# A change to a kernel

A Trainium2 kernel in Tile for eight cores. Each change is traced through the code before it is run; then its result is given, and at the end why.

## The inputs

From the reference program:

~~~python
D_MODEL = 1024
BATCH = 1
SEQ = 128
DEPTH = 1
DEC_BATCH = 1
DEC_SEQ = 1024
PAST_LEN = 128
GRID_W = 64
N_FOURIER_GROUPS = 4
FOURIER_GROUP = D_MODEL // 8
D_FOURIER = N_FOURIER_GROUPS * FOURIER_GROUP
N_HEADS = 8
QK_NOPE = D_MODEL // 16
QK_ROPE = D_MODEL // 32
V_DIM = D_MODEL // 16
Q_RANK = D_MODEL // 4
KV_RANK = D_MODEL // 8
D_ATTN = N_HEADS * V_DIM
ROPE_THETA = 10000.0
EPS = 1e-6
Q_BLOCK = 128
SPLITS = (D_FOURIER, D_FOURIER, Q_RANK, KV_RANK, QK_ROPE, D_ATTN, D_MODEL, D_MODEL)
D_IN = 2 * D_FOURIER + Q_RANK + KV_RANK + QK_ROPE + D_ATTN + 2 * D_MODEL
kernel_name = 'fnet_mla_gated_hybrid_dit_step'
_drawn_inputs = setup_float32
def setup_float32(seed: int = 0) -> dict:
    key = jax.random.key(0)
    ks = jax.random.split(key, 20)
    f32 = jnp.float32
    def nrm(k, shape, scale=1.0):
        return jax.random.normal(k, shape, dtype=f32) * scale
    return {
        'x_prompt': nrm(ks[0], (BATCH, SEQ, D_MODEL)),
        'x_sample': nrm(ks[1], (DEC_BATCH, DEC_SEQ, D_MODEL)),
        'cache_ckv': nrm(ks[2], (DEC_BATCH, DEPTH, PAST_LEN, KV_RANK)),
        'cache_krope': nrm(ks[3], (DEC_BATCH, DEPTH, PAST_LEN, QK_ROPE)),
        'c': nrm(ks[4], (DEC_BATCH, D_MODEL)),
        'c_ctx': nrm(ks[5], (D_MODEL,)),
        'w_ada': nrm(ks[6], (DEPTH, D_MODEL, 3 * D_MODEL), 0.5 * D_MODEL ** -0.5),
        'b_ada': nrm(ks[7], (DEPTH, 3 * D_MODEL), 0.02),
        'w_in': nrm(ks[8], (DEPTH, D_MODEL, D_IN), D_MODEL ** -0.5),
        'q_norm_g': 1.0 + nrm(ks[9], (DEPTH, Q_RANK), 0.02),
        'w_uq': nrm(ks[10], (DEPTH, Q_RANK, N_HEADS * (QK_NOPE + QK_ROPE)), Q_RANK ** -0.5),
        'kv_norm_g': 1.0 + nrm(ks[11], (DEPTH, KV_RANK), 0.02),
        'w_ukv': nrm(ks[12], (DEPTH, KV_RANK, N_HEADS * (QK_NOPE + V_DIM)), KV_RANK ** -0.5),
        'w_f_out': nrm(ks[13], (DEPTH, D_FOURIER, D_MODEL), D_FOURIER ** -0.5),
        'w_a_out': nrm(ks[14], (DEPTH, D_ATTN, D_MODEL), D_ATTN ** -0.5),
        'w_out': nrm(ks[15], (DEPTH, D_MODEL, D_MODEL), D_MODEL ** -0.5),
        'final_norm_g': 1.0 + nrm(ks[16], (D_MODEL,), 0.02),
    }
def setup_float32(seed=0):
    import zlib
    import numpy as np
    out = dict(_drawn_inputs(seed))
    spreads = {}
    factors = {'cache_ckv': 8.0,
     'cache_krope': 8.0,
     'q_norm_g': 8.0,
     'w_uq': 3.951,
     'final_norm_g': 2.857}
    for name, (base, spread) in spreads.items():
        noise = np.random.default_rng([zlib.crc32(name.encode()), seed]).standard_normal(out[name].shape)
        drawn = base * np.exp(spread * noise) if base else spread * noise
        out[name] = __import__('jax').numpy.asarray(drawn.astype(out[name].dtype))
    for name, factor in factors.items():
        out[name] = (out[name] * factor).astype(out[name].dtype)
    return out
def setup_inputs():
    return {k: jnp.asarray(v).astype(jnp.bfloat16) for k, v in setup_float32(0).items()}
~~~

## The kernel

This version passes the check below.

~~~python
import numpy as np
import concourse.bass as bass
import concourse.tile as tile
from concourse import mybir
from concourse.libnrt import PhysicalAddress
from concourse.kernels.custom_comms.operand import get_peer_info
ALLC = ("core_a", "core_b", "hbm")
G = [list(range(8))]
F32 = mybir.dt.float32
F16 = mybir.dt.float16
BF = mybir.dt.bfloat16
AF = mybir.ActivationFunctionType
ALU = mybir.AluOpType
EPS = 1e-6
QSCALE = 96.0 ** -0.5
def input_shard_spec():
    return {
        "x_prompt": (None, ALLC, None),
        "x_sample": (None, ALLC, None),
        "w_ada": (None, None, ALLC),
        "b_ada": (None, ALLC),
        "w_ukv": (None, None, ("core_a", "core_b")),
    }
def _tables():
    f16 = np.float16
    ident = np.eye(128)
    a = np.arange(128)
    ang = 2 * np.pi * np.outer(a, a) / 128
    til = np.zeros((128, 128))
    for (d, c0, g) in ((0, 8, -1.0), (8, 0, 1.0), (16, 24, -1.0), (24, 16, 1.0)):
        for i in range(8):
            til[96 + c0 + i, d + i] = g
    cst = np.concatenate([ident, til, np.cos(ang), np.sin(ang)], 1).astype(f16)
    n = np.arange(1024)
    row, col = n // 64, n % 64
    inv = 10000.0 ** (-np.arange(0, 16, 2) / 16)
    ar, ac = row[:, None] * inv, col[:, None] * inv
    an = np.concatenate([ar, ar, ac, ac], -1)
    cos, sin = np.cos(an).T, np.sin(an).T
    rope = np.zeros((8, 128, 144), np.float32)
    for r in range(8):
        for p in range(2):
            t = 128 * r + 2 * np.arange(64) + p
            c0 = p * 64
            rope[r, 0:32, c0:c0 + 64] = cos[:, t]
            rope[r, 32:64, c0:c0 + 64] = sin[:, t]
        rope[r, 0:32, 128:144] = 1.0
        rope[r, 64:128] = rope[r, 0:64] * QSCALE
    loc = np.concatenate([2 * np.arange(64), 2 * np.arange(64) + 1])
    seq = np.zeros((2, 128, 2, 4, 512), f16)
    pr = np.zeros((2, 128, 2, 64), f16)
    tp = np.arange(128)
    for p in range(2):
        k = 2 * np.arange(512) + p
        for r in range(4):
            th = 2 * np.pi * ((np.outer(128 * r + loc, k)) % 1024) / 1024
            seq[p, :, 0, r] = np.cos(th)
            seq[p, :, 1, r] = -np.sin(th)
        kp = 2 * np.arange(64) + p
        th = 2 * np.pi * (np.outer(tp, kp) % 128) / 128
        pr[p, :, 0] = np.cos(th)
        pr[p, :, 1] = -np.sin(th)
    sg = np.ones((8, 128, 1), np.float32)
    sg[1::2] = -1.0
    sel = np.zeros((8, 128, 8), np.float32)
    for r in range(8):
        sel[r, :, r] = 1.0
    rs = np.concatenate([rope, sg, sel], 2)
    tab = np.concatenate([pr.reshape(2, 128, 128), seq.reshape(2, 128, 4096)], 2)
    return cst, rs, tab
def _chip(arm):
    base = arm.logical - arm.logical % 8
    cores = [PhysicalAddress(arm.pa.node_id, arm.pa.rid, pnc) for pnc in range(8)]
    return arm.logical % 8, {q.to_logical() - base: q for q in cores}
def kernel(tc, ins, outs):
    nc = tc.nc
    cst_n, rs_n, tab_n = _tables()
    cst_d = nc.inline_tensor(cst_n, name="cst_tab")
    rs_d = nc.inline_tensor(rs_n, name="rope_tab")
    tab_d = nc.inline_tensor(tab_n, name="seq_tab")
    V, A, P, T = nc.vector, nc.scalar, nc.gpsimd, nc.tensor
    from contextlib import ExitStack
    with ExitStack() as st:
        sb = st.enter_context(tc.sbuf_pool(name="sb", bufs=1))
        wk = st.enter_context(tc.sbuf_pool(name="wk", bufs=2))
        pmm = st.enter_context(tc.psum_pool(name="pmm", bufs=2))
        psm = st.enter_context(tc.psum_pool(name="psm", bufs=3))
        pst = st.enter_context(tc.psum_pool(name="pst", bufs=2))
        po = st.enter_context(tc.psum_pool(name="po", bufs=1))
        st.enter_context(tc.manual_schedule())
        def mm(dt=F32, n=512):
            return pmm.tile([128, n], dt, name="mm", tag="mm")
        def m2(dt=F32, n=512):
            return psm.tile([128, n], dt, name="m2", tag="ps")
        def pi(ap):
            return ap.rearrange("q (p i) -> q p i", p=2)
        def ip(ap):
            return ap.rearrange("q (i p) -> q p i", p=2)
        modA = sb.tile([128, 8, 6], F32, name="modA")
        ckvA = sb.tile([128, 8, 144], F16, name="ckvA")
        K = [sb.tile([128, 8, 144], F16, name=f"K{a}") for a in range(2)]
        Kc = [sb.tile([128, 128], F16, name=f"Kc{a}") for a in range(2)]
        Qs = sb.tile([128, 2, 8, 64], F16, name="Qs")
        Qp = sb.tile([128, 2, 8, 8], F16, name="Qp")
        uR = sb.tile([128, 8, 144], BF, name="uR")
        XR = sb.tile([128, 8, 144], BF, name="XR")
        H = sb.tile([128, 2, 8, 160], F16, name="H")
        Mr = sb.tile([128, 8, 144], BF, name="Mr")
        yA = [sb.tile([128, 8, 256], BF, name=f"yA{h}") for h in range(4)]
        yP = sb.tile([128, 8, 129], F32, name="yP")
        xpA = sb.tile([16, 8, 128], BF, name="xpA")
        mgpA = sb.tile([128, 8, 8, 16], BF, name="mgpA")
        hT = H[:, 0]
        cc = st.enter_context(tc.collective(replica_groups=G, shared_outs=[xpA[:], modA[:], ckvA[:], K[0][0:96], K[1][0:96], Qs[0:96], Qp[0:96], uR[:], XR[:], H[:, 1], Mr[:], mgpA[:], *[t[:] for t in yA], yP[:]], sems=18))
        S = list(cc.sems)
        def gather(out, in_, pat, a2a=False):
            s = S.pop(0)
            inc = cc.remote_dma_broadcast_einops(out, in_, remote_sem=s, **({"rearrange": pat} if a2a else {"repeat": pat}))
            cc.wait_inc(s, inc, acquire=[out])
        def to_peer(out, in_):
            s = S.pop(0)
            for arm in tc.SwitchCoreId([mybir.EngineType.Pool], n=128):
                r, chip = _chip(arm)
                i = get_peer_info(arm.pa, chip[r ^ 1])
                cc.remote_dma(out, in_, remote_sem=s, pid=i.peer_pid, routing_id=i.peer_routing_id, dma_engine_mask=i.peer_dma_mask)
                cc.wait_inc(s, bin(i.peer_dma_mask).count("1"), acquire=[out])
        def to_root(first, pairs):
            ss_ = [S.pop(0) for _ in range(1 + len(pairs))]
            for arm in tc.SwitchCoreId([mybir.EngineType.Pool], n=128):
                r, chip = _chip(arm)
                i = get_peer_info(arm.pa, chip[0])
                mask = {n: bin(get_peer_info(q, chip[0]).peer_dma_mask).count("1") for n, q in chip.items()}
                for k, (s, (out, in_)) in enumerate(zip(ss_, [first] + pairs)):
                    if r or k == 0:
                        cc.remote_dma(out[:, r, :], in_, remote_sem=s, pid=i.peer_pid, routing_id=i.peer_routing_id, dma_engine_mask=i.peer_dma_mask)
                    if r == 0:
                        cc.wait_inc(s, sum(c for n, c in mask.items() if n or k == 0), acquire=[out])
        hist = []
        def sync_dep(a, b):
            tc.add_manual_dep(a.ins, b.ins.name, mybir.DependencyInfo(mybir.DependencyClass.Sync, mybir.DependencyReason.DATA), reason="pace")
        def load(out, in_, lag=2, after=None):
            d = nc.sync.dma_start(out=out, in_=in_)
            if lag and len(hist) >= lag:
                sync_dep(d, hist[-lag])
            if after is not None:
                sync_dep(d, after)
            hist.append(d)
        winv = ins["w_in"][0].rearrange("(k p) n -> p k n", p=128)
        def wtile(name, n, tag=None):
            return sb.tile([128, 8, n], BF, name=name, tag=tag or name)
        xt = sb.tile([128, 1024], BF, name="xt")
        xp = sb.tile([128, 128], BF, name="xp")
        cs = sb.tile([128, 2, 8], BF, name="cs")
        wada = sb.tile([128, 8, 384], BF, name="wada", tag="wada")
        bada = sb.tile([128, 3], BF, name="bada")
        cst = sb.tile([128, 512], F16, name="cst")
        nc.scalar.dma_start(out=cs[:, 0, :], in_=ins["c"][0].rearrange("(p k) -> p k", k=8))
        nc.scalar.dma_start(out=cs[:, 1, :], in_=ins["c_ctx"].rearrange("(p k) -> p k", k=8))
        A.preload_act_table_set("natural_log_exp_and_others")
        wadav = ins["w_ada"][0].rearrange("(p k) n -> p k n", k=8)
        nc.sync.dma_start(out=wada[:, 0:4, :], in_=wadav[:, 0:4, :])
        nc.sync.dma_start(out=xp[:], in_=ins["x_prompt"][0].rearrange("t (k d) -> (t k) d", k=8))
        nc.sync.dma_start(out=xt[:], in_=ins["x_sample"][0])
        nc.sync.dma_start(out=wada[:, 4:8, :], in_=wadav[:, 4:8, :])
        nc.sync.dma_start(out=bada[:], in_=ins["b_ada"][0].rearrange("(i m) -> m i", i=3))
        nc.sync.dma_start(out=cst[:, 0:256], in_=cst_d[:, 0:256])
        ident, dftc = cst[:, 0:128], cst[:, 256:512]
        wlr = wtile("wlr", 416)
        load(wlr[:, 0:4, :], winv[:, 0:4, 1024:1440], 0)
        pid = nc.sync.partition_id()
        par = nc.sync.snap(pid % 2)
        onc = sb.tile([128, 2, 128], BF, name="onc")
        wrm = sb.tile([128, 512], BF, name="wrm")
        epsT = sb.tile([128, 1], F32, name="epsT")
        ss = sb.tile([128, 2], F32, name="ss")
        nm = sb.tile([128, 2, 5], F16, name="nm")
        Vt = sb.tile([128, 10, 2, 65], BF, name="Vt")
        V.memset(wrm[:], 1.0)
        V.memset(epsT[:], EPS)
        blk = sb.tile([128, 128], F32, name="blk")
        P.memset(blk[:], 1.0)
        for base, a, b in ((0, -8, 1), (7, 8, -1)):
            P.affine_select(blk[:].rearrange("p (g i) -> p g i", i=8), blk[:].rearrange("p (g i) -> p g i", i=8), pattern=[[a, 16], [0, 8]], compare_op=ALU.is_ge, fill=0.0, base=base, channel_multiplier=b)
        P.memset(H[:, 0, :, 144:160], 0.0)
        P.memset(yP[:], 0.0)
        def warm(n):
            pw_ = po.tile([128, 512], F32, name="pwarm", tag="pr")
            for _ in range(n):
                T.matmul(pw_[:], wrm[:, 0:128], wrm[:], start=True, stop=True)
        warm(8)
        ex = sb.tile([128, 2, 8], F32, name="ex")
        A.activation(ex[:], cs[:], AF.Exp, scale=-1.0)
        V.tensor_scalar(ex[:], ex[:], 1.0, None, ALU.add)
        V.reciprocal(ex[:], ex[:])
        sc16 = sb.tile([128, 8, 2], F16, name="sc16")
        V.tensor_tensor(sc16[:].rearrange("p k c -> p c k"), ex[:], cs[:], ALU.mult)
        V.memset(onc[:, 0], 1.0 / 128)
        V.memset(onc[:, 1], 1.0 / 256)
        V.memset(nm[:], 0.0)
        P.memset(Vt[:, :, :, 64:65], 1.0)
        one2 = 2.0 ** -7 * (1 + 0x3C00 / 2.0 ** 23)
        def rows(t, v):
            ap = t[96:97] if v else t[96:128]
            if len(ap.shape) > 2:
                ap = ap.rearrange("p r c -> p (r c)") if len(ap.shape) == 3 else ap.rearrange("p a r c -> p (a r c)")
            P.memset(ap.bitcast(F32), one2 if v else 0.0)
        for t in (Qs, Qp, K[0], Kc[0], K[1], Kc[1]):
            rows(t, 0)
        for t in (K[0], Kc[0], K[1], Kc[1]):
            rows(t, 1)
        junk = sb.tile([128, 1024], BF, name="junk")
        rs = sb.tile([128, 2], F32, name="rs")
        A.activation(junk[:, 0:128], xp[:], AF.Square, accum_out=ss[:, 1:2])
        A.activation(junk[:], xt[:], AF.Square, accum_out=ss[:, 0:1])
        rsa = A.activation(rs[:, 0:1], ss[:, 0:1], AF.Ln, scale=1.0 / 1024, bias=epsT[:])
        A.activation(rs[:, 0:1], rs[:, 0:1], AF.Exp, scale=-0.5)
        xhp = sb.tile([128, 128], F16, name="xhp")
        pss = pst.tile([128, 512], F32, name="pss", tag="s2")
        T.matmul(pss[:, 0:1], blk[:], ss[:, 1:2], start=True, stop=True)
        A.activation(rs[:, 1:2], pss[:, 0:1], AF.Ln, scale=1.0 / 1024, bias=epsT[:])
        A.activation(rs[:, 1:2], rs[:, 1:2], AF.Exp, scale=-0.5)
        pa = mm()
        for kh in range(2):
            for i in range(3):
                for k in range(4 * kh, 4 * kh + 4):
                    T.matmul(pa[:, 2 * i:2 * i + 2], wada[:, k, i * 128:(i + 1) * 128], sc16[:, k, :], start=(k == 0 and i == 0), stop=(k == 7), skip_group_check=True)
            if kh == 0:
                warm(1)
        mods = sb.tile([128, 3, 2], F32, name="mods")
        madd = V.tensor_tensor(mods[:], pa[:, 0:6].rearrange("p (i c) -> p i c", c=2), bada[:].unsqueeze(2).broadcast_to([128, 3, 2]), ALU.add)
        gather(modA[:], mods[:].rearrange("p i c -> p (i c)"), "R p f -> S p R f")
        xh = sb.tile([128, 1024], F16, name="xh", tag="xh")
        for h in range(2):
            V.tensor_scalar(xh[:, 512 * h:512 * h + 512], xt[:, 512 * h:512 * h + 512], rs[:, 0:1], None, ALU.mult)
        rs_t = sb.tile([128, 153], F32, name="rs_t")
        load(wlr[:, 4:8, :], winv[:, 4:8, 1024:1440], 0, rsa)
        load(rs_t[:], rs_d[bass.ds(pid, 1)].rearrange("a p c -> (a p) c"), 0)
        rope, sg, sel = rs_t[:, 0:144], rs_t[:, 144:145], rs_t[:, 145:153]
        kg = sb.tile([128, 3], BF, name="kg")
        nc.sync.dma_start(out=kg[:, 0:1], in_=ins["kv_norm_g"][0].rearrange("(k p) -> p k", p=128))
        nc.sync.dma_start(out=kg[:, 1:3], in_=ins["q_norm_g"][0].rearrange("(k p) -> p k", p=128))
        wu = wtile("wu", 512)
        def load_w(t, c0, lag=2, step=None, after=None, hs=(0, 1)):
            for h in hs:
                if step is None:
                    src = winv[:, :, c0 + 256 * h:c0 + 256 * h + 256]
                else:
                    src = winv[:, :, bass.ds(nc.sync.snap(par * step + c0 + 256 * h), 256)]
                load(t[:, :, 256 * h:256 * h + 256], src, lag, after)
        load_w(wu, 0, 0, None, None, (0,))
        wuq = sb.tile([128, 2, 8, 96], BF, name="wuq", tag="wuq")
        load(wuq[:], ins["w_uq"][0].rearrange("(k p) (h e) -> p k h e", p=128, h=8), 0)
        wz = wtile("wz", 512)
        wg = [wtile(f"wg{i}", 512) for i in range(2)]
        load_w(wz, 512, 0, 928, None, (0,))
        cch = sb.tile([128, 160], BF, name="cch")
        nc.sync.dma_start(out=cch[:, 0:128], in_=ins["cache_ckv"][0, 0])
        nc.sync.dma_start(out=cch[:, 128:160], in_=ins["cache_krope"][0, 0])
        wukv = sb.tile([128, 2, 128], BF, name="wukv")
        nc.sync.dma_start(out=wukv[:], in_=ins["w_ukv"][0].rearrange("p (a e) -> p a e", a=2))
        nc.sync.dma_start(out=cst[:, 256:512], in_=cst_d[:, 256:512])
        tab = sb.tile([128, 4224], F16, name="tab")
        tabv = tab_d[bass.ds(par, 1)].rearrange("a p c -> (a p) c")
        prt = tab[:, 0:128].rearrange("p (a b) -> p a b", a=2)
        seq = tab[:, 128:4224].rearrange("p (a b c) -> p a b c", a=2, b=4)
        wfa = sb.tile([128, 4, 1024], BF, name="wfa")
        def load_fa(name):
            nc.sync.dma_start(out=wfa[:], in_=ins[name][0].rearrange("(k p) n -> p k n", p=128))
        gB = sb.tile([128, 1024], BF, name="gB", tag="wada")
        wop = sb.tile([128, 8, 128], BF, name="wop", tag="wlr")
        xps = sb.tile([16, 8, 128], BF, name="xps", tag="wuq")
        xpc = sb.tile([128, 128], BF, name="xpc")
        gPo = sb.tile([128, 128], BF, name="gPo")
        wo = sb.tile([128, 8, 1024], BF, name="wo")
        wov = ins["w_out"][0].rearrange("(k p) n -> p k n", p=128)
        pts = []
        for h in range(2):
            pt = mm(F16, 512)
            pv = pt[:].rearrange("p (k c) -> p k c", k=4)
            pts.append(pv)
            for k in range(4):
                d0 = (2 * k + h) * 128
                T.transpose(pv[:, k, :], xh[:, d0:d0 + 128], ident)
        ptp = pst.tile([128, 1024], F16, name="ptp", tag="s2")
        V.tensor_scalar(xhp[:], xp[:], rs[:, 1:2], None, ALU.mult)
        T.transpose(ptp[:, 0:128], xhp[:], ident)
        warm(4)
        mv = modA[:].rearrange("p r (i c) -> p (r i) c", c=2)
        sc1 = sb.tile([128, 8, 2], F32, name="sc1")
        V.tensor_scalar(sc1[:], mv[:, 8:16, :], 1.0, None, ALU.add)
        tpm = sb.tile([128, 8, 16], F32, name="tpm", tag="tpm")
        V.tensor_tensor(tpm[:], ptp[:, 0:128].rearrange("q (t k) -> q k t", k=8), sc1[:, :, 1:2].broadcast_to([128, 8, 16]), ALU.mult)
        V.tensor_tensor(hT[:, :, 128:144].rearrange("q k (p i) -> q k p i", p=2), tpm[:].rearrange("q k (i p) -> q k p i", p=2),
                        mv[:, 0:8, 1:2].unsqueeze(3).broadcast_to([128, 8, 2, 8]), ALU.add)
        for kk in range(8):
            pv = pts[kk % 2][:, kk // 2]
            if kk % 2 == 0:
                hv = V.tensor_scalar(pi(hT[:, kk, 0:128]), ip(pv), sc1[:, kk, 0:1], mv[:, kk, 0:1], ALU.mult, ALU.add)
            else:
                A.activation(pi(hT[:, kk, 0:128]), ip(pv), AF.Identity, scale=sc1[:, kk, 0:1], bias=mv[:, kk, 0:1])
        gBc = sb.tile([128, 8, 128], F16, name="gBc", tag="gBc")
        gRow = sb.tile([128, 1024], F16, name="gRow", tag="xh")
        def g_bc(h):
            P.tensor_scalar(gBc[:, 4 * h:4 * h + 4], mv[:, 16 + 4 * h:20 + 4 * h, 0:1].broadcast_to([128, 4, 128]), 0.5, None, ALU.mult)
        g_bc(0)
        to_peer(H[:, 1], H[:, 0])
        g_bc(1)
        wr = sb.tile([128, 2, 8, 128], BF, name="wr")
        for (d, s) in ((104, 64), (120, 80)):
            P.tensor_copy(wr[:, :, :, d:d + 8], wuq[:, :, :, s:s + 8])
        kgf = sb.tile([128, 3], F32, name="kgf")
        wkv = sb.tile([128, 2, 2, 64], BF, name="wkv")
        wk_ap = wkv[:, 0].rearrange("c a e -> c (a e)")
        wv_ap = wkv[:, 1].rearrange("c a e -> c (a e)")
        c16 = sb.tile([128, 160], F16, name="c16")
        cT = sb.tile([128, 128], F16, name="cT")
        pl = m2()
        pk = m2()
        KO = (1, 0, 3, 2, 5, 4, 7, 6)
        for k in KO:
            for g, c0 in ((0, 256), (1, 0), (2, 128)):
                T.matmul(pl[:, 144 * g:144 * g + 144], wlr[:, k, c0:c0 + 128], hT[:, k, 0:144], start=(k == 1 and g == 0), stop=(k == 6), skip_group_check=True)
        for k in KO:
            T.matmul(pk[:, 0:144], wlr[:, k, 288:416], hT[:, k, 0:144], start=(k == 1), stop=(k == 6))
        sq = sb.tile([128, 432], BF, name="sq")
        A.activation(sq[:, 144:432], pl[:, 144:432], AF.Square)
        A.activation(sq[:, 0:144], pl[:, 0:144], AF.Square)
        krs = sb.tile([32, 144], F16, name="krs")
        kr0 = sb.tile([128, 144], F16, name="kr0", tag="kr0")
        kt1 = sb.tile([32, 144], F32, name="kt1")
        kt2 = sb.tile([32, 144], F32, name="kt2")
        V.tensor_copy(kr0[96:128], pk[96:128, 0:144])
        V.tensor_copy(kgf[:], kg[:])
        V.tensor_tensor(kt1[:], pk[96:128, 0:144], rope[0:32, :], ALU.mult)
        uS = sb.tile([128, 4, 2, 144], BF, name="uS")
        def u_part(h):
            pu = mm()
            for t in range(2):
                g = 2 * h + t
                for k in range(8):
                    T.matmul(pu[:, t * 144:(t + 1) * 144], wu[:, k, g * 128:(g + 1) * 128], hT[:, k, 0:144], start=(k == 0), stop=(k == 7))
            return pu
        def u_evac(h, pu):
            A.copy(uS[:, 2 * h:2 * h + 2, 0, :], pu[:, 0:288].rearrange("p (a c) -> p a c", a=2))
            P.tensor_copy(uS[:, 2 * h:2 * h + 2, 1, :], uS[:, 2 * h:2 * h + 2, 0, :])
        pn = pst.tile([128, 512], F32, name="pn", tag="s2")
        pn2 = m2()
        pr_ = pst.tile([128, 512], F32, name="pr_", tag="s2")
        T.matmul(pn[:, 144:288], onc[:, 1], sq[:, 144:288], start=True, stop=False)
        T.matmul(pn[:, 144:288], onc[:, 1], sq[:, 288:432], start=False, stop=True)
        T.matmul(pn2[:, 0:144], onc[:, 0], sq[:, 0:144], start=True, stop=True)
        pu0 = u_part(0)
        T.matmul(pr_[0:32, 0:144], cst[96:128, 128:160], kr0[96:128], start=True, stop=True)
        rl = sb.tile([128, 288], F32, name="rl", tag="rl")
        A.activation(rl[:, 144:288], pn[:, 144:288], AF.Ln, bias=epsT[:])
        A.activation(rl[:, 144:288], rl[:, 144:288], AF.Exp, scale=-0.5)
        A.activation(rl[:, 0:144], pn2[:, 0:144], AF.Ln, bias=epsT[:])
        A.activation(rl[:, 0:144], rl[:, 0:144], AF.Exp, scale=-0.5)
        for (d, s) in ((96, 72), (112, 88)):
            A.activation(wr[:, :, :, d:d + 8], wuq[:, :, :, s:s + 8], AF.Copy, scale=-1.0)
        u_evac(0, pu0)
        A.preload_act_table_set("exp_and_others")
        ckvn = sb.tile([128, 144], F16, name="ckvn")
        cqn = sb.tile([128, 2, 144], F16, name="cqn")
        for t in range(2):
            V.scalar_tensor_tensor(cqn[:, t, :], pl[:, 144 * (t + 1):144 * (t + 2)], kgf[:, t + 1:t + 2], rl[:, 144:288], ALU.mult, ALU.mult)
        for h in range(2):
            V.tensor_copy(wr[:, :, 4 * h:4 * h + 4, 0:96], wuq[:, :, 4 * h:4 * h + 4, :])
        kvn = V.scalar_tensor_tensor(ckvn[:], pl[:, 0:144], kgf[:, 0:1], rl[:, 0:144], ALU.mult, ALU.mult)
        V.tensor_tensor(kt2[:], pr_[0:32, 0:144], rope[32:64, :], ALU.mult)
        krl = V.tensor_tensor(krs[:], kt1[:], kt2[:], ALU.add)
        gather(ckvA[:], ckvn[:], "R q c -> S q R c")
        gather(K[0][64:96], krs[:], "R q c -> S q R c")
        gather(K[1][64:96], krs[:], "R q c -> S q R c")
        load_w(wz, 512, 0, 928, krl, (1,))
        qs = sb.tile([96, 8, 2, 64], F16, name="qs")
        qsp = sb.tile([96, 8, 2, 8], F16, name="qsp")
        def sp(ap):
            return ap[:, :, 0:128].rearrange("q a (p i) -> q a p i", p=2)
        def prm(ap):
            return ap[:, :, 128:144].rearrange("q a (p i) -> q a p i", p=2)
        pqs = []
        for j in range(4):
            pq = mm() if j == 0 else (pst.tile([128, 512], F32, name="pq", tag="s2") if j < 3 else m2())
            for a in range(2):
                for k in range(2):
                    T.matmul(pq[:, a * 144:(a + 1) * 144], wr[:, k, 2 * j + a, :], cqn[:, k, :], start=(k == 0), stop=(k == 1))
            pqs.append(pq[:, 0:288].rearrange("p (a c) -> p a c", a=2))
        pgr = []
        for h in range(2):
            pg = m2()
            for k in range(4):
                T.matmul(pg[:, k * 128:(k + 1) * 128], gBc[:, 4 * h + k, :], ident, start=True, stop=True)
            pgr.append(pg)
        qts = [sb.tile([128, 2, 144], F16, name=f"qt{j}") for j in range(4)]
        qt2 = [sb.tile([96, 2, 144], F16, name=f"qu{j}") for j in range(4)]
        def q_mult(j):
            V.tensor_tensor(qts[j][64:128], pqs[j][64:128], rope[64:128, :].unsqueeze(1).broadcast_to([64, 2, 144]), ALU.mult)
        qlast = [None]
        def q_rest(j):
            qo = qs[:, 2 * j:2 * j + 2].rearrange("q p a i -> q a p i")
            qpo = qsp[:, 2 * j:2 * j + 2].rearrange("q p a i -> q a p i")
            (A.copy, P.tensor_copy, A.copy, V.tensor_copy)[j](qt2[j][64:96], qts[j][96:128])
            A.activation(qo[0:64], sp(pqs[j][0:64]), AF.Copy, scale=QSCALE)
            A.activation(qpo[0:64], prm(pqs[j][0:64]), AF.Copy, scale=QSCALE)
            qlast[:] = [V.tensor_tensor(qo[64:96], sp(qts[j][64:96]), sp(qt2[j][64:96]), ALU.add)]
            P.tensor_tensor(qpo[64:96], prm(qts[j][64:96]), prm(qt2[j][64:96]), ALU.add)
        q_mult(0)
        for j in range(4):
            if j < 3:
                q_mult(j + 1)
            q_rest(j)
            if j == 2:
                P.tensor_copy(c16[:], cch[:])
        load_w(wu, 0, 0, None, qlast[0], (1,))
        load_w(wg[0], 1952, 0, 1024, qlast[0], (0,))
        load(xps[:], ins["x_prompt"][0].rearrange("t (s c) -> t s c", s=8), 0)
        load_w(wg[0], 1952, 3, 1024, None, (1,))
        load_w(wg[1], 2464, 2, 1024)
        for (c0, c1) in ((0, 2176), (2176, 4224)):
            load(tab[:, c0:c1], tabv[:, c0:c1])
        with tc.If(par == 0) as cmp:
            load_fa("w_f_out")
        with cmp.Else():
            load_fa("w_a_out")
        for h in range(4):
            load(wo[:, 2 * h:2 * h + 2, :], wov[:, 2 * h:2 * h + 2, :])
        load(wop[:], ins["w_out"][0].rearrange("(k p) (r n) -> r p k n", p=128, r=8)[bass.ds(pid, 1)].rearrange("a p k n -> (a p) k n"))
        load(gPo[:], ins["final_norm_g"].rearrange("(r n) -> r n", r=8)[bass.ds(pid, 1)].broadcast_to([128, 128]))
        load(gB[:], ins["final_norm_g"][:].unsqueeze(0).broadcast_to([128, 1024]))
        gather(Qs[0:96], qs[:], "R q S a i -> S q a R i", a2a=True)
        gather(Qp[0:96], qsp[:], "R q S a i -> S q a R i", a2a=True)
        gPc = sb.tile([128, 8], F32, name="gPc")
        gps = sb.tile([128, 1], F32, name="gps")
        sz = sb.tile([128, 4, 2, 144], BF, name="sz")
        tg = sb.tile([128, 8, 2, 144], F16, name="tg")
        hx = [H[:, :, k, 0:144] for k in range(8)]
        def fillers():
            for g in range(4):
                pz = mm()
                for k in range(8):
                    T.matmul(pz[:, 0:288], wz[:, k, g * 128:(g + 1) * 128], hx[k], start=(k == 0), stop=(k == 7))
                tz = wk.tile([128, 288], F32, name="tz")
                A.activation(tz[:], pz[:, 0:288], AF.Tanh, scale=0.5)
                zc = wk.tile([128, 288], BF, name="zc")
                A.copy(zc[:], pz[:, 0:288])
                P.tensor_scalar(tz[:], tz[:], 1.0, None, ALU.add)
                P.tensor_tensor(sz[:, g].rearrange("p o c -> p (o c)"), tz[:], zc[:], ALU.mult)
                yield
            for g in range(8):
                pg = mm()
                for k in range(8):
                    T.matmul(pg[:, 0:288], wg[g // 4][:, k, (g % 4) * 128:(g % 4 + 1) * 128], hx[k], start=(k == 0), stop=(k == 7))
                A.activation(tg[:, g].rearrange("p o c -> p (o c)"), pg[:, 0:288], AF.Tanh, scale=0.5)
                yield
        fl = fillers()
        def fill(n=1):
            for _ in range(n):
                next(fl, None)
        V.tensor_copy(wkv[:].rearrange("c t a e -> c a t e"), wukv[:].rearrange("c a (t e) -> c a t e", t=2))
        cp = sb.tile([128, 8, 8, 2], F16, name="cp")
        V.tensor_copy(cp[:], ckvA[:, :, 128:144].rearrange("c r (p i) -> c r i p", p=2))
        V.tensor_copy(gRow[:, 512:1024], pgr[1][:])
        ckf = ckvA[:].rearrange("c r i -> c (r i)")
        def k_mm(n):
            pkk = m2() if n else pst.tile([128, 512], F32, name="pkk", tag="s2")
            T.matmul(pkk[:, 0:384], wk_ap, ckf[:, n * 384:(n + 1) * 384], start=True, stop=True)
            return pkk
        def k_ev(n, pkk):
            for a in range(2):
                dst, src = K[a][0:64].rearrange("c r i -> c (r i)")[:, n * 384:(n + 1) * 384], pkk[64 * a:64 * a + 64, 0:384]
                (A.copy if n == 1 else V.tensor_copy)(dst, src)
        fill(1)
        A.copy(gRow[:, 0:512], pgr[0][:])
        fill(1)
        kb0 = k_mm(0)
        pc = po.tile([128, 256], F16, name="pc", tag="pr")
        T.transpose(pc[:, 0:128], c16[:, 0:128], ident)
        T.transpose(pc[0:32, 128:256], c16[:, 128:160], ident)
        V.tensor_copy(cT[:], pc[:, 0:128])
        for a in range(2):
            A.copy(Kc[a][64:96, :], pc[0:32, 128:256])
        k_ev(0, kb0)
        k_ev(1, k_mm(1))
        pkc = m2()
        T.matmul(pkc[:, 0:128], wk_ap, cT[:], start=True, stop=True)
        V.tensor_copy(Kc[0][0:64, :], pkc[0:64, 0:128])
        V.tensor_copy(Kc[1][0:64, :], pkc[64:128, 0:128])
        fill(1)
        k_ev(2, k_mm(2))
        kp = [sb.tile([128, 8, 8, 2], F16, name=f"kp{a}") for a in range(2)]
        for a in range(2):
            V.tensor_copy(kp[a][:], K[a][:, :, 128:144].rearrange("c r (p i) -> c r i p", p=2))
        vs = [ckvA[:, r, 0:128] for r in range(8)] + [cT[:], cp[:].rearrange("c r i p -> c (r i p)")]
        for n in range(0, 10, 4):
            pvv = pst.tile([128, 512], F32, name="pvv", tag="s2") if n < 8 else po.tile([128, 512], F32, name="pvv", tag="pr")
            m = min(4, 10 - n)
            for t in range(m):
                T.matmul(pvv[:, t * 128:(t + 1) * 128], vs[n + t], wv_ap, start=True, stop=True)
            (V.tensor_copy if n == 4 else A.copy)(Vt[:, n:n + m, :, 0:64], pvv[:, 0:m * 128].rearrange("p (t a e) -> p t a e", t=m, a=2))
        fill(1)
        Xs = sb.tile([128, 8, 144], BF, name="Xs")
        Xv = Xs[:].rearrange("c (i b) (o t) -> c i b o t", b=2, o=2)
        on = sb.tile([128, 4, 2, 64], F16, name="on")
        onp = sb.tile([64, 2, 64], F16, name="onp")
        QA = [Qs[:, a].rearrange("q r i -> q (r i)") for a in range(2)]
        QP = [Qp[:, a].rearrange("q r i -> q (r i)") for a in range(2)]
        mxs = sb.tile([128, 2, 4, 3], F32, name="mxs")
        KP = [kp[a][:].rearrange("c r i p -> c (r i p)") for a in range(2)]
        UN = [(a, f) for a in range(2) for f in range(2)]
        AX = mybir.AxisListType.X
        def max_step(u, s):
            a, f = UN[u]
            ps = m2()
            if s == 0:
                for t in range(2):
                    q0 = (2 * f + t) * 128
                    T.matmul(ps[:, t * 128:(t + 1) * 128], QA[a][:, q0:q0 + 128], Kc[a][:], start=True, stop=True)
                if f == 0:
                    T.matmul(ps[0:64, 256:384], QP[a][:], KP[a], start=True, stop=True)
                V.tensor_reduce(mxs[:, a, 2 * f:2 * f + 2, 2:3], ps[:, 0:256].rearrange("p (t k) -> p t k", t=2), AX, ALU.max)
                if f == 0:
                    V.tensor_reduce(nm[0:64, a, 4:5], ps[0:64, 256:384], AX, ALU.max, negate=True)
            else:
                t, n = 2 * f + (s - 1) // 2, (s - 1) % 2
                T.matmul(ps[:], QA[a][:, t * 128:(t + 1) * 128], K[a][:, 4 * n:4 * n + 4, 0:128], start=True, stop=True)
                V.tensor_reduce(mxs[:, a, t, n:n + 1], ps[:], AX, ALU.max)
                if s == 4:
                    V.tensor_reduce(nm[:, a, 2 * f:2 * f + 2], mxs[:, a, 2 * f:2 * f + 2, :], AX, ALU.max, negate=True)
        def row(u):
            a, f = UN[u]
            prow = m2(F16, 384)
            for t in range(2):
                T.transpose(prow[0:1, t * 128:(t + 1) * 128], nm[:, a, 2 * f + t:2 * f + t + 1], ident)
            if f == 0:
                T.transpose(prow[0:1, 256:384], nm[:, a, 4:5], ident)
            A.copy(QA[a][96:97, 256 * f:256 * f + 256], prow[0:1, 0:256])
            if f == 0:
                A.copy(QP[a][96:97], prow[0:1, 256:320])
        pov = [None, None]
        pes = {}
        def s_step(u, s):
            a, f = UN[u]
            if f == 0 and s == 0:
                pov[a] = po.tile([128, 5, 65], F32, name="pov", tag="pr")
            pe = wk.tile([128, 512], BF, name="pe", bufs=4)
            s2 = pst.tile([128, 512], F32, name="s2", tag="s2")
            q = QA[a][:, 256 * f:256 * f + 256]
            if s < 4:
                n = 512
                for j in range(2):
                    T.matmul(s2[:, 256 * j:256 * j + 256], K[a][:, 2 * s + j, 0:128], q, start=True, stop=True)
            else:
                n = 256 if f else 320
                T.matmul(s2[:, 0:256], Kc[a][:], q, start=True, stop=True)
                if f == 0:
                    T.matmul(s2[:, 256:320], KP[a], QP[a], start=True, stop=True)
            A.activation(pe[:, 0:n], s2[:, 0:n], AF.Exp)
            pes[u, s] = pe
        def p_v(u, s):
            a, f = UN[u]
            pe = pes.pop((u, s))
            for j in range(2 if s < 4 else 1):
                kt = 2 * s + j
                for t in range(2):
                    T.matmul(pov[a][:, 2 * f + t, :], pe[:, 256 * j + t * 128:256 * j + (t + 1) * 128], Vt[:, kt, a, :], start=(u % 2 == 0 and kt == 0 and t == 0), stop=(kt == 8), skip_group_check=True)
            if s == 4 and f == 0:
                T.matmul(pov[a][0:64, 4, :], pe[:, 256:320], Vt[:, 9, a, :], start=False, stop=True, skip_group_check=True)
        def norm_o(a):
            rc = wk.tile([128, 5], F32, name="rc")
            p_ = pov[a]
            V.reciprocal(rc[:, 0:4].unsqueeze(2), p_[:, 0:4, 64:65])
            V.reciprocal(rc[0:64, 4:5], p_[0:64, 4, 64:65])
            V.scalar_tensor_tensor(on[:, :, a, :], p_[:, 0:4, 0:64], 0.5, rc[:, 0:4].unsqueeze(2).broadcast_to([128, 4, 64]), ALU.mult, ALU.mult)
            V.tensor_scalar(onp[:, a, :], p_[0:64, 4, 0:64], rc[0:64, 4:5], 0.5, ALU.mult, ALU.mult)
        uc = sb.tile([128, 4, 128], F16, name="uc", tag="rl")
        up = sb.tile([128, 8, 8, 2], F16, name="up")
        ud = sb.tile([128, 5, 256], F16, name="ud")
        def dft_c(n, m):
            pd = mm()
            for t in range(m):
                l = uc[:, n + t] if n + t < 4 else up[:].rearrange("c r i p -> c (r i p)")
                T.matmul(pd[:, t * 256:(t + 1) * 256], l, dftc, start=True, stop=True)
            V.tensor_copy(ud[:, n:n + m, :], pd[:, 0:m * 256].rearrange("p (t f) -> p t f", t=m))
        wog = sb.tile([128, 8, 1024], BF, name="wog")
        def w_gate(k):
            V.tensor_tensor(wog[:, k, :], wo[:, k, :], gRow[:], ALU.mult)
        scl = 0.5 / float(np.sqrt(1024 * 128.0))
        pfs = []
        def pf_part(cs2):
            if cs2 == 0:
                pfs.append(m2())
            for r in range(4):
                T.matmul(pfs[0][:], ud[:, r, cs2 * 128:(cs2 + 1) * 128], seq[:, cs2, r, :], start=(cs2 == 0 and r == 0), stop=(cs2 == 1 and r == 3))
        def pf_out():
            A.activation(Xv[:, :, 0, :, 0:64], pfs[0][:].rearrange("c (i o t) -> c i o t", i=4, o=2), AF.Copy, scale=scl)
            pfp = m2()
            for cs2 in range(2):
                T.matmul(pfp[:, 0:64], ud[:, 4, cs2 * 128:(cs2 + 1) * 128], prt[:, cs2, :], start=(cs2 == 0), stop=(cs2 == 1))
            A.activation(Xv[:, :, 0, :, 64:72], pfp[:, 0:64].rearrange("c (i o t) -> c i o t", i=4, o=2), AF.Copy, scale=0.5 / 128.0)
        steps = [(u, s) for u in range(4) for s in range(5)]
        EX, LAG, PV = {}, 7, 2
        for i in range(21 + LAG + PV):
            if i in (6, 21):
                row((i - 6) // 5)
            if i < 20:
                max_step(*steps[i])
            elif i < 23:
                dft_c(*((0, 2), (2, 2), (4, 1))[i - 20])
            elif i == 27:
                fill()
            elif i in (24, 25):
                pf_part(i - 24)
            elif i == 26:
                pf_out()
            if i == 1:
                u_evac(1, u_part(1))
            if i == 1:
                gather(uR[:], uS[:].rearrange("c g p i -> c (g p) i"), "R c S i -> S c R i", a2a=True)
                gather(xpA[:], xps[:], "R t S c -> S t R c", a2a=True)
                for r in range(8):
                    load(xpc[16 * r:16 * r + 16, :], xpA[:, r, :], 0)
            if i == 4:
                P.tensor_tensor(gPc[:], mv[:, 16:24, 1], sel, ALU.mult)
                P.tensor_scalar(gPc[:], gPc[:], 0.5, None, ALU.mult)
            if i in (3, 5, 20):
                fill()
            if i == 8:
                P.tensor_scalar(uc[:], uR[:, 4:8, 0:128], sg[:, 0:1], None, ALU.mult)
                P.tensor_tensor(uc[:], uc[:], uR[:, 0:4, 0:128], ALU.add)
                P.tensor_copy(up[:], uR[:, :, 128:144].rearrange("c r (p i) -> c r i p", p=2))
            if i == 22:
                V.tensor_reduce(gps[:], gPc[:], AX, ALU.add)
            if 20 < i < 29:
                w_gate(i - 21)
            if i in (11, 16):
                row((i - 6) // 5)
            if 0 <= i - LAG < 20:
                s_step(*steps[i - LAG])
            j = i - LAG - PV - (i > 18)
            if i != 19 and 0 <= j < 20:
                p_v(*steps[j])
                if j == 9:
                    norm_o(0)
        norm_o(1)
        fill(1)
        pA = m2(F16, 576)
        for t in range(4):
            T.transpose(pA[:, t * 128:(t + 1) * 128], on[:, t].rearrange("q a e -> q (a e)"), ident)
        T.transpose(pA[:, 512:576], onp[:].rearrange("q a e -> q (a e)"), ident[0:64, 0:64])
        pAs = pA[:, 0:512].rearrange("c (i o t) -> c i o t", i=4, o=2)
        pAp = pA[:, 512:576].rearrange("c (i o t) -> c i o t", i=4, o=2)
        for o in range(2):
            V.tensor_copy(Xv[:, :, 1, o, 0:64], pAs[:, :, 1 - o, :])
            V.tensor_copy(Xv[:, :, 1, o, 64:72], pAp[:, :, 1 - o, :])
        gather(XR[:], Xs[:], "R c S i -> S c R i", a2a=True)
        fill(100)
        A.preload_act_table_set("natural_log_exp_and_others")
        Xm = sb.tile([128, 4, 2, 144], BF, name="Xm")
        M = sb.tile([128, 2, 8, 144], BF, name="M")
        mg = sb.tile([128, 8, 128], BF, name="mg")
        mgp = sb.tile([128, 8, 16], BF, name="mgp")
        def mg_add(k):
            V.tensor_tensor(mg[:, k:k + 2].rearrange("c k (i p) -> c k p i", p=2), M[:, 0, k:k + 2, 0:128].rearrange("c k (p i) -> c k p i", p=2),
                            Mr[:, k:k + 2, 0:128].rearrange("c k (p i) -> c k p i", p=2), ALU.add)
        def mgp_add(k):
            P.tensor_tensor(mgp[:, k:k + 4], M[:, 0, k:k + 4, 128:144], Mr[:, k:k + 4, 128:144], ALU.add)
        for o in range(2):
            for c0, n, t0 in ((0, 64, 0), (128, 8, 64)):
                V.tensor_tensor(Xm[:, :, o, c0:c0 + 2 * n].rearrange("c g (p i) -> c g p i", p=2),
                                XR[:, :, o * 72 + t0:o * 72 + t0 + n].rearrange("c (g p) i -> c g p i", p=2),
                                sz[:, :, o, c0:c0 + 2 * n].rearrange("c g (p i) -> c g p i", p=2), ALU.mult)
        for n in range(8):
            py = mm() if n % 2 else pst.tile([128, 512], F32, name="py", tag="s2")
            for k in range(4):
                T.matmul(py[:, 0:288], wfa[:, k, n * 128:(n + 1) * 128], Xm[:, k].rearrange("c o t -> c (o t)"), start=(k == 0), stop=(k == 3))
            V.scalar_tensor_tensor(M[:, :, n, :], tg[:, n], 1.0, py[:, 0:288].rearrange("p (o c) -> p o c", o=2), ALU.add, ALU.mult)
            if n % 4 == 3:
                to_peer(Mr[:, n - 3:n + 1], M[:, 1, n - 3:n + 1])
            if n == 6:
                mg_add(0)
        pws = [m2(), m2(), m2()]
        PW = [pws[0][:], pws[1][:, 0:256], pws[2][:, 0:256]]
        WC = ((0, 512), (512, 768), (768, 1024))
        for h in range(3):
            T.matmul(PW[h], ident, xt[:, WC[h][0]:WC[h][1]], start=True, stop=False)
        mgp_add(0)
        mg_add(2)
        mgp_add(4)
        mg_add(4)
        mg_add(6)
        gather(mgpA[:].rearrange("q r k t -> q r (k t)"), mgp[:].rearrange("q k t -> q (k t)"), "R q c -> S q R c")
        s3 = sb.tile([128, 4], F32, name="s3")
        r3 = sb.tile([128, 4], F32, name="r3")
        pp = po.tile([128, 8, 16], F32, name="pp", tag="pr")
        def w_main(kh, h, k0=None, k1=None):
            for k in range(4 * kh if k0 is None else k0, 4 * kh + 4 if k1 is None else k1):
                T.matmul(PW[h], mg[:, k, :], wog[:, k, WC[h][0]:WC[h][1]], start=False, stop=(k == 7))
        ppx = pst.tile([128, 512], F32, name="ppx", tag="s2")
        oT = sb.tile([128, 128], F16, name="oT", tag="kr0")
        zp = sb.tile([128, 129], F32, name="zp", tag="tpm")
        yt = sb.tile([128, 1024], BF, name="yt", tag="gBc")
        ys = [yt[:, 256 * h:256 * h + 256] for h in range(4)]
        for h in range(3):
            w_main(0, h)
        T.matmul(ppx[:, 0:128], ident, xpc[:], start=True, stop=False)
        w_main(1, 0)
        for k in range(8):
            T.matmul(pp[:], wop[:, k, :], mgpA[:, :, k, :], start=(k == 0), stop=(k == 7))
        V.tensor_scalar(oT[:].rearrange("q (r i p) -> q r p i", r=8, p=2), pp[:].rearrange("q r (p i) -> q r p i", p=2), gps[:], None, ALU.mult)
        w_main(1, 1)
        T.matmul(ppx[:, 0:128], oT[:], ident, start=False, stop=True)
        w_main(1, 2)
        A.activation(junk[:, 0:512], PW[0], AF.Square, accum_out=s3[:, 0:1])
        A.activation(junk[:, 768:1024], PW[1], AF.Square, accum_out=s3[:, 2:3])
        V.tensor_scalar(r3[:, 0:1], s3[:, 0:1], 1.0 / 1024, EPS, ALU.mult, ALU.add)
        V.tensor_tensor(zp[:, 0:128], ppx[:, 0:128], gPo[:], ALU.mult)
        V.scalar_tensor_tensor(r3[:, 0:1], s3[:, 2:3], 1.0 / 1024, r3[:, 0:1], ALU.mult, ALU.add)
        A.activation(junk[:, 512:640], ppx[:, 0:128], AF.Square, accum_out=zp[:, 128:129])
        A.activation(junk[:, 640:896], PW[2], AF.Square, accum_out=s3[:, 1:2])
        A.activation(r3[:, 1:2], s3[:, 1:2], AF.Ln, scale=1.0 / 1024, bias=r3[:, 0:1])
        A.activation(r3[:, 1:2], r3[:, 1:2], AF.Exp, scale=-0.5)
        pso = mm(F16, 256)
        T.transpose(pso[:, 0:128], cp[:].rearrange("c r i p -> c (r i p)"), ident)
        T.transpose(pso[:, 128:160], kp[0][64:96].rearrange("c r i p -> c (r i p)"), ident[64:96, 64:96])
        sto = sb.tile([128, 160], BF, name="sto")
        V.tensor_copy(sto[:], pso[:, 0:160])
        nc.sync.dma_start(out=outs[2][0, 0], in_=sto[:, 0:128])
        nc.sync.dma_start(out=outs[3][0, 0], in_=sto[:, 128:160])
        for h in range(4):
            src = PW[0][:, 256 * h:256 * h + 256] if h < 2 else PW[h - 1]
            V.scalar_tensor_tensor(ys[h], src, r3[:, 1:2], gB[:, 256 * h:256 * h + 256], ALU.mult, ALU.mult)
        to_root((yP[:], zp[:]), [(yA[h][:], ys[h]) for h in range(4)])
        A.activation(junk[:, 0:8], yP[:, :, 128:129].rearrange("t r o -> t (r o)"), AF.Copy, accum_out=r3[:, 2:3])
        A.activation(r3[:, 3:4], r3[:, 2:3], AF.Ln, scale=1.0 / 1024, bias=epsT[:])
        A.activation(r3[:, 3:4], r3[:, 3:4], AF.Exp, scale=-0.5)
        jv, yv = junk[:].rearrange("t (r d) -> t r d", r=8), yP[:, :, 0:128]
        V.tensor_scalar(jv[:, 4:8], yv[:, 4:8], r3[:, 3:4], None, ALU.mult)
        A.activation(jv[:, 0:4], yv[:, 0:4], AF.Copy, scale=r3[:, 3:4])
        o1 = outs[1][0].rearrange("(r t) d -> t r d", r=8)
        with tc.If(pid == 0):
            for h in range(2):
                nc.sync.dma_start(out=o1[:, 0, 512 * h:512 * h + 512], in_=yt[:, 512 * h:512 * h + 512])
            for h in range(2):
                nc.sync.dma_start(out=outs[0][0][:, 512 * h:512 * h + 512], in_=junk[:, 512 * h:512 * h + 512])
            for h in range(4):
                nc.sync.dma_start(out=o1[:, 1:8, 256 * h:256 * h + 256], in_=yA[h][:, 1:8, :])
~~~

## The check

Each version is built for the chip and then run in the instruction-level simulator with its race detector on. The run must end, and the outputs must be finite and agree with the reference within bounds. A version can fail by a data race, a semaphore race, a deadlock, NaN or inf, wrong values, a read of memory that it has not written, or a refusal by the build. The simulator fills memory that was never written with NaN and refuses most reads of bytes that still belong to an earlier tile. Tile gives a tile its slot at its first write; tiles of one tag take their slots in the order in which the code first writes them, while other ready work may be reordered; a deadlock over slots is found when the kernel is built. The race detector takes semaphore waits and drains, with what follows from them, as order. Queue order serves between TensorE's matmuls and transposes, except in the row-tile case below; on another engine it does not order a compute instruction's write after an earlier compute instruction's read, whatever the distance. It also counts as data races, when nothing orders them, two engines on one PSUM bank and 32-partition quadrant, reads included; two matmuls from different row tiles of one tiling mode into one bank and quadrant; and two Pool instructions in which different Q7 cores both read or both write the same 16 partitions, the cores being counted from each operand's start partition. A wait on an engine's compute instruction covers its earlier compute instructions. Most reads of SBUF or PSUM bytes last written under another tensor's name are refused, padding included.

## Change 1, to the kernel above

~~~diff
--- before.py
+++ after.py
@@ -107,11 +107,11 @@
         H = sb.tile([128, 2, 8, 160], F16, name="H")
         Mr = sb.tile([128, 8, 144], BF, name="Mr")
         yA = [sb.tile([128, 8, 256], BF, name=f"yA{h}") for h in range(4)]
-        yP = sb.tile([128, 8, 129], F32, name="yP")
+        yP = sb.tile([128, 8, 65], F32, name="yP")
         xpA = sb.tile([16, 8, 128], BF, name="xpA")
         mgpA = sb.tile([128, 8, 8, 16], BF, name="mgpA")
         hT = H[:, 0]
-        cc = st.enter_context(tc.collective(replica_groups=G, shared_outs=[xpA[:], modA[:], ckvA[:], K[0][0:96], K[1][0:96], Qs[0:96], Qp[0:96], uR[:], XR[:], H[:, 1], Mr[:], mgpA[:], *[t[:] for t in yA], yP[:]], sems=18))
+        cc = st.enter_context(tc.collective(replica_groups=G, shared_outs=[xpA[:], modA[:], ckvA[:], K[0][0:96], K[1][0:96], Qs[0:96], Qp[0:96], uR[:], XR[:], H[:, 1], Mr[:], mgpA[:], *[t[:] for t in yA], yP[:]], sems=19))
         S = list(cc.sems)
         def gather(out, in_, pat, a2a=False):
             s = S.pop(0)
@@ -698,7 +698,7 @@
                 T.matmul(PW[h], mg[:, k, :], wog[:, k, WC[h][0]:WC[h][1]], start=False, stop=(k == 7))
         ppx = pst.tile([128, 512], F32, name="ppx", tag="s2")
         oT = sb.tile([128, 128], F16, name="oT", tag="kr0")
-        zp = sb.tile([128, 129], F32, name="zp", tag="tpm")
+        zp = sb.tile([128, 65], F32, name="zp", tag="tpm")
         yt = sb.tile([128, 1024], BF, name="yt", tag="gBc")
         ys = [yt[:, 256 * h:256 * h + 256] for h in range(4)]
         for h in range(3):
@@ -714,9 +714,9 @@
         A.activation(junk[:, 0:512], PW[0], AF.Square, accum_out=s3[:, 0:1])
         A.activation(junk[:, 768:1024], PW[1], AF.Square, accum_out=s3[:, 2:3])
         V.tensor_scalar(r3[:, 0:1], s3[:, 0:1], 1.0 / 1024, EPS, ALU.mult, ALU.add)
-        V.tensor_tensor(zp[:, 0:128], ppx[:, 0:128], gPo[:], ALU.mult)
+        V.tensor_tensor(zp[:, 0:64].bitcast(BF), ppx[:, 0:128], gPo[:], ALU.mult)
         V.scalar_tensor_tensor(r3[:, 0:1], s3[:, 2:3], 1.0 / 1024, r3[:, 0:1], ALU.mult, ALU.add)
-        A.activation(junk[:, 512:640], ppx[:, 0:128], AF.Square, accum_out=zp[:, 128:129])
+        A.activation(junk[:, 512:640], ppx[:, 0:128], AF.Square, accum_out=zp[:, 64:65])
         A.activation(junk[:, 640:896], PW[2], AF.Square, accum_out=s3[:, 1:2])
         A.activation(r3[:, 1:2], s3[:, 1:2], AF.Ln, scale=1.0 / 1024, bias=r3[:, 0:1])
         A.activation(r3[:, 1:2], r3[:, 1:2], AF.Exp, scale=-0.5)
@@ -730,18 +730,20 @@
         for h in range(4):
             src = PW[0][:, 256 * h:256 * h + 256] if h < 2 else PW[h - 1]
             V.scalar_tensor_tensor(ys[h], src, r3[:, 1:2], gB[:, 256 * h:256 * h + 256], ALU.mult, ALU.mult)
-        to_root((yP[:], zp[:]), [(yA[h][:], ys[h]) for h in range(4)])
-        A.activation(junk[:, 0:8], yP[:, :, 128:129].rearrange("t r o -> t (r o)"), AF.Copy, accum_out=r3[:, 2:3])
+        to_root((yP[:], zp[:]), [(yA[0][64 * e:64 * e + 64], ys[0][64 * e:64 * e + 64]) for e in range(2)] + [(yA[h][:], ys[h]) for h in range(1, 4)])
+        A.activation(junk[:, 0:8], yP[:, :, 64:65].rearrange("t r o -> t (r o)"), AF.Copy, accum_out=r3[:, 2:3])
         A.activation(r3[:, 3:4], r3[:, 2:3], AF.Ln, scale=1.0 / 1024, bias=epsT[:])
         A.activation(r3[:, 3:4], r3[:, 3:4], AF.Exp, scale=-0.5)
-        jv, yv = junk[:].rearrange("t (r d) -> t r d", r=8), yP[:, :, 0:128]
-        V.tensor_scalar(jv[:, 4:8], yv[:, 4:8], r3[:, 3:4], None, ALU.mult)
-        A.activation(jv[:, 0:4], yv[:, 0:4], AF.Copy, scale=r3[:, 3:4])
+        jv, yv = junk[:].rearrange("t (r d) -> t r d", r=8), yP[:, :, 0:64].bitcast(BF)
+        V.tensor_scalar(jv[:, 3:8], yv[:, 3:8], r3[:, 3:4], None, ALU.mult)
+        A.activation(jv[:, 0:3], yv[:, 0:3], AF.Copy, scale=r3[:, 3:4])
         o1 = outs[1][0].rearrange("(r t) d -> t r d", r=8)
         with tc.If(pid == 0):
             for h in range(2):
                 nc.sync.dma_start(out=o1[:, 0, 512 * h:512 * h + 512], in_=yt[:, 512 * h:512 * h + 512])
-            for h in range(2):
-                nc.sync.dma_start(out=outs[0][0][:, 512 * h:512 * h + 512], in_=junk[:, 512 * h:512 * h + 512])
-            for h in range(4):
+            for c0, c1 in ((0, 384), (384, 1024)):
+                nc.sync.dma_start(out=outs[0][0][:, c0:c1], in_=junk[:, c0:c1])
+            for e in range(2):
+                nc.sync.dma_start(out=o1[64 * e:64 * e + 64, 1:8, 0:256], in_=yA[0][64 * e:64 * e + 64, 1:8, :])
+            for h in range(1, 4):
                 nc.sync.dma_start(out=o1[:, 1:8, 256 * h:256 * h + 256], in_=yA[h][:, 1:8, :])
~~~

### Trace

**Step 1. Hunks in order.**
- `yP` shrinks from `[128, 8, 129]` to `[128, 8, 65]` F32. It stays in `shared_outs`.
- `sems` goes from 18 to 19.
- `zp` shrinks from 129 to 65 F32 columns, tag `tpm`.
- The prompt product is written through `zp[:, 0:64].bitcast(BF)`, and its sum of squares moves from column 128 to 64.
- `to_root` gets five pairs: two partition halves of `yA[0]`/`ys[0]`, then `yA[1..3]`.
- `yv` is a bf16 view of `yP[:, :, 0:64]`. The V/A split of `jv` moves from 4/4 to 5/3.
- The output DMAs of `junk` split at column 384, and that of `yA[0]` splits at partition 64.

**Step 2. Semaphore count.** Does `S.pop(0)` run dry or leave a mismatch? `gather` calls: modA, ckvA, K[0], K[1], Qs, Qp, uR, xpA, XR, mgpA, which is 10. `to_peer` calls: H once, Mr at n=3 and n=7, which is 3. `to_root` before: 1+4 = 5, giving 18. Now `range(1 + len(pairs))` with `len(pairs)` = 2+3 = 5 gives 6, so 19. This equals `sems=19`.

**Step 3. `zp` layout and slot.** 128 bf16 values take 256 bytes, which is 64 F32 columns, bytes 0..255 of a partition. The accumulator column 64 is bytes 256..259. The two writers, V and A, touch disjoint bytes and together fill all 260, so `remote_dma(..., in_=zp[:])` reads nothing unwritten. Tag `tpm` is shared with `tpm`, `[128, 8, 16]` F32 = 512 bytes, so 260 fits. `tpm` was last read by the V op forming `hT[:, :, 128:144]`, far earlier, and is not read after `zp` is first written.

**Step 4. Legality of the product write.** The line is `V.tensor_tensor(zp[:, 0:64].bitcast(BF), ppx[:, 0:128], gPo[:], ALU.mult)`. The output view is `[128, 128]` bf16 in SBUF, and both inputs are `[128, 128]`. One input is in PSUM and one in SBUF, within the one-PSUM-input rule of the Trainium skill. The narrow-write rule concerns PSUM destinations only, and this destination is SBUF. The accumulator output at column 64 stays F32 and reads the unrounded `ppx`, so the norm loses nothing.

V and A both read the bank of `ppx`. Could they collide? They are two accesses of one PSUM tile by two engines, which Tile puts in sequence by bank. The edit leaves those reads and their order in place.

**Step 5. Remote write of `yP`.** `out[:, r, :]` is `[128, 65]` F32 against `zp[:]` `[128, 65]` F32. Shapes match for r=0, r=3 and r=7; row r starts at byte 260r, which is 4-byte aligned, and the last ends at 2080 = 8·260. On core 0 the wait for k=0 sums the mask counts over all eight senders, its own included, and acquires all of `yP`.

On cores 1..7 no arrival occurs. The earlier `P.memset(yP[:], 0.0)` covers all 65 columns, so their reads find zero. Zero bits are bf16 zero, and `Ln` sees EPS as bias. No NaN arises there.

**Step 6. Bitcast of a strided view.** `yP[:, :, 0:64].bitcast(BF)` has F32 strides (row, 65, 1). A narrowing cast must give strides of 130 and 1 with 128 elements. The last dimension is contiguous, so a faithful view exists: row r starts at bf16 element 130r, byte 260r, and ends before the sum column. Any builder condition on casting a non-contiguous 3-D view is not printed. The existing `rows` helper bitcasts partition slices only in the widening direction. This remains a small risk.

**Step 7. Split of `yA[0]`.** For e=0, `out` is `yA[0][0:64]`, `[64, 8, 256]`; `out[:, r, :]` is `[64, 256]`; `in_` is `ys[0][0:64]`, `[64, 256]`. For e=1 both sides start at partition 64. Source and destination partitions agree, and the union is 128 rows. `ys[0]` is an AP of `yt`, whose columns 0:256 are written by the h=0 `scalar_tensor_tensor`.

Does the increment count still hold at 64 partitions? Root waits for the sum of popcounts of `peer_dma_mask` over n=1..7. By the skill's divisor rule, which is stated for DGE copies, 64 rows split over 16 engines just as 128 do. The mask's width and the internals of `remote_dma` are not printed, but nothing in the shape forces fewer engines.

Each half has its own semaphore, so an increment for e=1 cannot meet the wait for e=0.

**Step 8. Order of the Pool arms.** On core 0: k=0 sends to itself, then waits; k=1..5 only wait. On core 5: six sends and no wait. Senders need nothing from root at this point, so no cycle forms. `zip(ss_, [first] + pairs)` pairs six with six.

**Step 9. Final scaling.** `jv[:, 3:8]` is columns 384..1023 by V, and `jv[:, 0:3]` is 0..383 by A. Inputs are `yv[:, 3:8]` and `yv[:, 0:3]`, shapes `[128, 5, 128]` and `[128, 3, 128]`. Together they cover all eight ranks.

V now also overwrites `junk` 384..511, last written by A's Square of `PW[0]`. Is that ordered? V needs `r3[:, 3:4]`, made by a later Exp on A, and a wait on an engine's compute instruction covers its earlier compute instructions. A's scratch write `junk[:, 0:8]` precedes A's `jv[:, 0:3]`, with the `r3` chain of waits between them.

**Step 10. Statistic.** `yP[:, :, 64:65]` is `[128, 8, 1]`, reduced to `[128, 8]` with an F32 accumulator. On root it sums eight per-rank sums of 128 squares, which 1/1024 scales correctly.

**Step 11. Output DMAs.** `junk` goes out as 0:384 (A) and 384:1024 (V), matching the engines' split. For `yA[0]`, `o1[64e:64e+64, 1:8, 0:256]` is `[64, 7, 256]`, the same as its source. h=1..3 cover columns 256..1023, and rank 0 comes from `yt`. Every output byte is written once, by HWDGE copies without a cast: `junk` and `yA` are bf16 as before. Each read follows its acquire.

**Step 12. Accuracy.** The prompt output now rounds to bf16 once before scaling and once after. That adds at most about 2^-9 relative per element, the size of the final rounding, and the sample path through `yA` already travels as bf16 after scaling. The exact bounds are not printed.

**Step 13. Weighing.** No fault was found. The riskiest new access is the strided bf16 read of `yP`; its bytes are closed by `remote_dma(out[:, r, :], in_, ...)` with equal 260-byte rows and by the wait that acquires `yP`. What remains is a builder objection to that bitcast, or an increment count that depends on 64 partitions. The forecast is that the version passes.

Verdict before the run: it passes the check (chance of passing: 87 in 100).

### Result

The version passed the check.

## Why change 1 passed

A near version produced NaN or inf:

~~~text
concourse.bass_interp.WorkerFailure: Worker process crashed during simulation: 3 (exit code 1), 4 (exit code 1), 6 (exit code 1), 8 (exit code 1)
Worker 3 raised bass_rust.NonfiniteError: zp_1901 has 1 nan elements, 0.006009615384615385%
(The other workers' errors are in this exception's `raised`, and on stderr.)
~~~

From that version to this one:

~~~diff
--- before.py
+++ after.py
@@ -108,5 +108,5 @@
         Mr = sb.tile([128, 8, 144], BF, name="Mr")
         yA = [sb.tile([128, 8, 256], BF, name=f"yA{h}") for h in range(4)]
-        yP = sb.tile([128, 8, 130], BF, name="yP")
+        yP = sb.tile([128, 8, 65], F32, name="yP")
         xpA = sb.tile([16, 8, 128], BF, name="xpA")
         mgpA = sb.tile([128, 8, 8, 16], BF, name="mgpA")
@@ -699,5 +699,5 @@
         ppx = pst.tile([128, 512], F32, name="ppx", tag="s2")
         oT = sb.tile([128, 128], F16, name="oT", tag="kr0")
-        zp = sb.tile([128, 130], BF, name="zp", tag="tpm")
+        zp = sb.tile([128, 65], F32, name="zp", tag="tpm")
         yt = sb.tile([128, 1024], BF, name="yt", tag="gBc")
         ys = [yt[:, 256 * h:256 * h + 256] for h in range(4)]
@@ -715,7 +715,7 @@
         A.activation(junk[:, 768:1024], PW[1], AF.Square, accum_out=s3[:, 2:3])
         V.tensor_scalar(r3[:, 0:1], s3[:, 0:1], 1.0 / 1024, EPS, ALU.mult, ALU.add)
-        V.tensor_tensor(zp[:, 0:128], ppx[:, 0:128], gPo[:], ALU.mult)
+        V.tensor_tensor(zp[:, 0:64].bitcast(BF), ppx[:, 0:128], gPo[:], ALU.mult)
         V.scalar_tensor_tensor(r3[:, 0:1], s3[:, 2:3], 1.0 / 1024, r3[:, 0:1], ALU.mult, ALU.add)
-        A.activation(junk[:, 512:640], ppx[:, 0:128], AF.Square, accum_out=zp[:, 128:130].bitcast(F32))
+        A.activation(junk[:, 512:640], ppx[:, 0:128], AF.Square, accum_out=zp[:, 64:65])
         A.activation(junk[:, 640:896], PW[2], AF.Square, accum_out=s3[:, 1:2])
         A.activation(r3[:, 1:2], s3[:, 1:2], AF.Ln, scale=1.0 / 1024, bias=r3[:, 0:1])
@@ -732,8 +732,8 @@
             V.scalar_tensor_tensor(ys[h], src, r3[:, 1:2], gB[:, 256 * h:256 * h + 256], ALU.mult, ALU.mult)
         to_root((yP[:], zp[:]), [(yA[0][64 * e:64 * e + 64], ys[0][64 * e:64 * e + 64]) for e in range(2)] + [(yA[h][:], ys[h]) for h in range(1, 4)])
-        A.activation(junk[:, 0:8], yP[:, :, 128:130].bitcast(F32).rearrange("t r o -> t (r o)"), AF.Copy, accum_out=r3[:, 2:3])
+        A.activation(junk[:, 0:8], yP[:, :, 64:65].rearrange("t r o -> t (r o)"), AF.Copy, accum_out=r3[:, 2:3])
         A.activation(r3[:, 3:4], r3[:, 2:3], AF.Ln, scale=1.0 / 1024, bias=epsT[:])
         A.activation(r3[:, 3:4], r3[:, 3:4], AF.Exp, scale=-0.5)
-        jv, yv = junk[:].rearrange("t (r d) -> t r d", r=8), yP[:, :, 0:128]
+        jv, yv = junk[:].rearrange("t (r d) -> t r d", r=8), yP[:, :, 0:64].bitcast(BF)
         V.tensor_scalar(jv[:, 3:8], yv[:, 3:8], r3[:, 3:4], None, ALU.mult)
         A.activation(jv[:, 0:3], yv[:, 0:3], AF.Copy, scale=r3[:, 3:4])
~~~

The weak place is one tile carrying 128 bf16 products and one fp32 sum of squares. The message, with the lines that differ, shows the simulator testing `zp` for NaN in the dtype of the view that reads it, here the whole `zp[:]` that `to_root` sends, not by the view that wrote it.

The near version declared `zp` as `[128, 130]` BF and put the sum in `zp[:, 128:130].bitcast(F32)`. The low half of that fp32 value is arbitrary mantissa bits, read as a bf16 number; if its bits 14 to 7 are all ones and a lower bit is set, it is a NaN. The message fits: 1 / (128 · 130) = 1 / 16640 = 0.0060096 %. It names the tile, not the element, but the passing version leaves only the low half: there the same sum is a finite fp32 element, so its high half is no NaN, and the same bf16 products of all eight cores reach finite outputs. With evenly spread bits this is about 1 in 256 per partition, which fits some workers failing and others not.

Here `zp = sb.tile([128, 65], F32, name="zp", tag="tpm")` makes the sum a true fp32 element. Two packed bf16 products read as one fp32 take their exponent from the upper product, so the word is finite whenever that product is finite. `yP`, which receives these rows, is read in both versions only through a bf16 view of the products and an fp32 view of the sum, so its packing gives this test nothing to refuse. On a chip those bits are only bytes.

The trace in hindsight. Steps 3 to 5 settled layout, legality and transfer, but no step asked how the packed bytes look in the dtype of the view that reads them, `zp[:]`; step 4's "The accumulator output at column 64 stays F32" comes nearest.

Step 8 is false in "k=0 sends to itself, then waits; k=1..5 only wait": `cc.wait_inc` by default executes nothing and holds no engine; later accesses of the acquired buffers wait.

The counts hold: 10 + 3 + 6 = 19 semaphores and 8 · 260 = 2080 bytes. Step 6 rested on an unprinted bitcast rule and step 7 on the unprinted mask; the pass settles both for the simulator. Step 12's unprinted bounds are settled too, but its "at most about 2^-9" is false: bf16 keeps 8 significant bits, so one rounding to nearest can be off by up to about 2^-8 relative.

To carry over. When a change packs two dtypes into one tile, check what each stored word means in the dtype of every view that reads it: fp32 bits read as bf16 can look like NaN to the simulator, while finite bf16 pairs read as fp32 cannot.
